# A change to a kernel

A Trainium2 kernel in raw Bass. Each change is traced through the code before it is run; then its result is given, and at the end why.

## The inputs

From the reference program:

~~~python
D_MODEL = 1024
BATCH = 1
SEQ = 256
DEPTH = 1
N_HEADS = 8
HEAD_DIM = 64
ATTN_WIDTH = N_HEADS * HEAD_DIM
IDX_HEADS = 8
IDX_DIM = 64
TOPK_MAX = 256
Q_BLOCK = 128
CONV_CH = 512
CONV_WIDTH = 31
D_FF = -(-8 * D_MODEL // (3 * 256)) * 256
N_MOD = 6
EPS = 1e-6
CHUNK = 64
N_MEM = 256
ROPE_THETA = 10000.0
NEG = -1e30
A_HEADS = 4
A_DK = 64
A_DV = 2 * A_DK
A_QK_W = A_HEADS * 2 * A_DK
A_WIDTH = A_HEADS * A_DV
B_HEADS = 8
B_DH = 64
B_WIDTH = B_HEADS * B_DH
B_LEFT_CHUNKS = 8
B_MAX_REL = 256
X_HEADS = 4
X_DH = D_MODEL // X_HEADS
D_FF_2 = -(-(8 * D_MODEL) // (3 * 256)) * 256
OFF_QA = 0
OFF_KA = OFF_QA + A_QK_W
OFF_VA = OFF_KA + A_QK_W
OFF_QB = OFF_VA + A_WIDTH
OFF_KB = OFF_QB + B_WIDTH
OFF_VB = OFF_KB + B_WIDTH
OFF_GA = OFF_VB + B_WIDTH
OFF_GB = OFF_GA + D_MODEL
IN_COLS = OFF_GB + D_MODEL
_drawn_inputs = setup_inputs
def setup_inputs(seed=0):
    out = dict(first_inputs(seed))
    for name, value in second_inputs(seed + 1).items():
        if name != "x":
            out[name + "_2"] = value
    return out
def setup_inputs(seed=0):
    import zlib
    import numpy as np
    out = dict(_drawn_inputs(seed))
    spreads = {}
    factors = {'norm_mix_g': 4.509,
     'b_dw': 6.16,
     'conv_ln_g': 8.0,
     'conv_ln_b': 8.0,
     'norm_ffn_g': 7.095,
     'lam_q1_2': 8.0,
     'lam_k1_2': 3.133,
     'rel_bias_2': 7.682,
     'norm_cross_g_2': 8.0,
     'norm_mem_g_2': 7.19,
     'lam_q2_2': 3.784,
     'lam_k2_2': 2.764,
     'norm_ffn_g_2': 8.0}
    for name, (base, spread) in spreads.items():
        noise = np.random.default_rng([zlib.crc32(name.encode()), seed]).standard_normal(out[name].shape)
        drawn = base * np.exp(spread * noise) if base else spread * noise
        out[name] = __import__('jax').numpy.asarray(drawn.astype(out[name].dtype))
    for name, factor in factors.items():
        out[name] = (out[name] * factor).astype(out[name].dtype)
    return out
~~~

## The kernel

This version passes the check below. Parts that the changes do not touch are left out, as marked.

~~~python
from contextlib import ExitStack
import concourse.bass as bass
from concourse import mybir
from concourse.alu_op_type import AluOpType as ALU
F32 = mybir.dt.float32
F32R = mybir.dt.float32r
ACT = mybir.ActivationFunctionType
AX_X = mybir.AxisListType.X
P = 128
SEQ = 256
TT = SEQ // P
D = 1024
KD = D // P
W = 512
# ... lines 15 to 26 left out
BLK = 2048
PIECE = 1024
RAW = 4
RING = 4
IN1 = 5192
IN2 = 5120
C_Q, C_K, C_V, C_QI, C_KI, C_WI, C_U, C_GA, C_GB = 0, 512, 1024, 1536, 2048, 2112, 2120, 3144, 4168
# ... lines 34 to 36 left out
IN1_COLS = (C_U, C_U + W, C_QI, C_Q, C_K, C_V, C_GA, C_GA + W, C_GB, C_GB + W)
IN2_COLS = (E_QB, E_KB, E_QA, E_KA, E_VB)
def constants(np):
# ... lines 40 to 43 left out
    parts["half"] = np.full((P, KD), -0.5)
# ... lines 45 to 52 left out
    cos, sin = np.cos(ang).astype(np.float32), np.sin(ang).astype(np.float32)
    parts["cos"] = np.concatenate([cos, cos], 1).reshape(TT, P, 64).transpose(1, 0, 2).reshape(P, TT * 64)
    parts["sin"] = np.concatenate([-sin, sin], 1).reshape(TT, P, 64).transpose(1, 0, 2).reshape(P, TT * 64)
    at, n = {}, 0
    for name, a in parts.items():
# ... lines 58 to 64 stand in the diff
P_PA, U_PA = 41, 11
P_PC, U_PC = 45, 13
P_OUT1, U_OUT1 = 49, 15
P_FI1, U_FI1 = 57, 17
P_FO1, U_FO1 = 101, 17
# ... lines 70 to 80 left out
P_END = 277
def block_of(p):
    return (p // 2, p % 2) if p <= P_SMALL else (1 + (p - 1) // 2, (p - 1) % 2)
def pair_blocks(b):
    pairs = [q for p in (P_FI1, P_FI2) for q in range(block_of(p)[0], block_of(p)[0] + 2 * NSLAB_FF + 2)]
# ... lines 86 to 97 stand in the diff
    0, 8, 16, 24, 32, 40, 48, 52, 56, 60, 61
V_ROWS = V_ADA + 48
FILL = (2,) + (1,) * 14 + (0,)
ADA_AT = (0, 1, 2, 7, 8, 9, 10, 11)
MIXED = (("h", E_VA), ("k", W), ("h", E_GA), ("h", E_GA + W), ("h", E_GB), ("h", E_GB + W), ("v", 0))
# ... lines 103 to 106 left out
LOOP_PIECES = sum(FILL2)
AHEAD_PIECES = 4 + sum(AHEAD2)
A1_TAPS = (1,) + (9,) * 10 + (7,)
LATE_TILES = {11: 1, 12: 1, 13: 1, 14: 1, 15: 3}
def filled(n, fill=FILL):
    return sum(fill[:max(n, 0)])
def build(nc, a, out):
# ... lines 114 to 126 left out
    raw = sb("raw_weights", [P, RAW, BLK])
    w_hi = sb("w_hi", [P, RING, PIECE], F32R)
    w_lo = sb("w_lo", [P, RING, PIECE], F32R)
# ... lines 130 to 139 left out
    f_h1 = sb("feature_rows_early", [P, KD, SEQ], at=f_at)
# ... lines 141 to 151 left out
    def C(name, lo=0, hi=None):
        c0, c1 = cols[name]
        return const[:, c0 + lo:(c1 if hi is None else c0 + hi)]
# ... lines 155 to 204 left out
    y2_rows = z[:, :, W:2 * W]
    k_rows = mem_v = z[:, :, E_QB:E_QB + D]
    merged = z[:, :, 0:D]
    bank = [nc.alloc_psum_tensor(f"bank{i}", [P, W], F32) for i in range(8)]
    def S(name):
        return nc.alloc_semaphore(name)
    raw_landed = [S(f"raw_landed{i}") for i in range(RAW)]
    second_landed = [S(f"second_half_landed{i}") for i in range(RAW)]
    hi_ready, lo_ready, piece_used = S("hi_ready"), S("lo_ready"), S("piece_used")
    acc_free = [S("acc0_free"), S("acc1_free")]
    acc_done = S("acc0_done")
    small_landed = S("small_landed")
    late_landed = S("late_landed")
    final_landed = S("final_landed")
    ada_landed = [S("ada_landed0"), S("ada_landed1")]
    ada_start_landed = [S(f"ada_start_landed{n}") for n in range(8)]
    ada_step = S("ada_step")
    nt = {k: S("norm_" + k) for k in ("sumsq", "mean", "rstd", "rows0", "rows1", "turned", "feat_act",
                                      "feat_dve", "hi", "lo")}
    out_done = S("out_done")
    class Named:
        def __init__(self):
            self.made = {}
        def __getitem__(self, name):
            if name not in self.made:
                self.made[name] = S(name)
            return self.made[name]
    sem = Named()
    FAMILIES = [("attention", ("a1_", "b_", "d_", "x_"),
                 {n: (16, 16, 8, 8) for n in ("scores", "turned", "pT", "pv")}
                 | {"negmax": (0, 0, 0, 8), "max": (16, 16, 16, 8), "exp": (16, 16, 16, 8), "bias": (16, 8, 0, 0), "recip": (1, 1, 16, 2)}),
                ("projection", ("m1_", "m2_", "m3_"),
                 {n: (4, 4, 4) for n in ("merged", "merged_turned", "hi", "lo")}),
# ... lines 238 to 248 left out
    def after(tag, name, value):
        _, tags, counts = family(tag)
        base = sum(counts[name][:tags.index(tag)]) if name in counts else 0
# ... lines 252 to 260 left out
    w2 = {n: a[n].rearrange("o k n -> (o k) n") for n in (
        "w_in", "w_attn_proj", "w_conv_proj", "w_out", "w_ffn_in", "w_ffn_out", "w_ada",
# ... lines 263 to 275 left out
    def ada_count(slab):
        return 8 * slab - sum(pe_tiles(n) for n in range(min(2 * slab, 8)))
# ... lines 278 to 285 left out
    def _(sp):
        sp.dma_start(c_cols[:], a["c"].rearrange("o (k p) -> p (o k)", p=P), allow_slow_non_contiguous=True).then_inc(sem["c_landed"], 16)
        early = cols["half"][1]
        sp.dma_start(const[:, 0:early], const_dram[:, 0:early]).then_inc(sem["const_landed"], 16)
# ... lines 290 to 293 left out
        for name, r, n in rows:
            sp.dma_start(vec_rows[r:r + n, :], a[name].rearrange("o (k p) -> (o k) p", p=P)).then_inc(small_landed, 16)
        sp.dma_start(tap_rows[:], a["w_dw"].rearrange("o t i c -> (o t i) c")).then_inc(small_landed, 16)
        sp.wait_ge(*ada_signal(1))
        sp.dma_start(x[:], a["x"].rearrange("o (t p) d -> p (o t) d", p=P)).then_inc(sem["x_landed"], 16)
# ... lines 299 to 308 stand in the diff
            elif wide == "pair":
                dst = dst.rearrange("p (k h n) -> p k h n", k=4, h=2)
                sp.dma_start(dst[:, :, 1, :], src[1]).then_inc(second_landed[b % RAW], 16)
                dst, src = dst[:, :, 0, :], src[0]
            elif wide == "long":
                dst = dst.rearrange("p (k n) -> p k n", k=2)
                if pair_blocks(b):
                    sp.dma_start(dst[:, 1, :], src[:, 1, :]).then_inc(second_landed[b % RAW], 16)
# ... lines 317 to 319 left out
            sp.dma_start(dst, src).then_inc(raw_landed[b % RAW], 16)
        for j in range(2):
            sp.wait_ge(*ada_signal(6 + j))
            load(j, slab_src(w2["w_in"], 4 * j, IN1_COLS[0]))
        load(2, w2["w_in"].rearrange("(k p) n -> p k n", p=P)[:, :, C_KI:C_U], "small")
        load(3, slab_src(w2["w_in"], 0, IN1_COLS[1]))
        sp.dma_start(const[:, early:], const_dram[:, early:]).then_inc(sem["shapes_landed"], 16)
        load(4, slab_src(w2["w_in"], 4, IN1_COLS[1]))
        for s, c in enumerate(IN1_COLS[2:]):
            for j in range(2):
                load(5 + 2 * s + j, slab_src(w2["w_in"], 4 * j, c))
        sp.dma_start(final_g[:], a["norm_final_g"].partition_broadcast(P)).then_inc(final_landed, 16)
        for n, name in enumerate(("lam_q1_2", "lam_k1_2", "lam_q2_2", "lam_k2_2")):
            sp.dma_start(lam[:, n, :], a[name].rearrange("o d -> (o d)").partition_broadcast(P)).then_inc(late_landed, 16)
        b = 21
        for c in range(2):
            load(b + c, slab_src(w2["w_attn_proj"], 0, c * W))
        for c in range(2):
            load(b + 2 + c, slab_src(w2["w_conv_proj"], 0, c * W))
        b = 25
        for j in range(4):
            load(b + j, slab_src(w2["w_out"], 4 * (j // 2), (j % 2) * W))
        def load_ff(b, win, wout):
            for j in range(2):
                load(b + j, pair_src(win, 4 * j, 0), "pair")
            with sp.Fori(0, 5) as i:
# ... lines 346 to 351 left out
            with sp.Fori(0, 2) as i:
                for j in range(4):
                    load(b + 3 + j, v[:, bass.ds(i * 8 + (6 + 2 * j), 2), :], "long", i, 8)
        sp.wait_ge(sem["conv_lo"], 2)
        sp.dma_start(mem_rows[:], a["mem_2"].rearrange("o (t p) d -> p (o t) d", p=P)).then_inc(sem["mem_landed"], 16)
        load_ff(29, w2["w_ffn_in"], w2["w_ffn_out"])
        rb = a["rel_bias_2"].rearrange("o h r -> (o h) r")
        sp.wait_ge(sem["mem_turned"], 4)
        sp.wait_ge(sem["mem_sumsq"], TT)
        src = bass.AP(tensor=rb.tensor, offset=rb.offset + 1 + P, ap=[[1, P], [2 * SEQ + 1, HEADS], [1, SEQ]])
        sp.dma_start(rel_rows[:], src).then_inc(sem["rel_landed"], 16)
        for j in range(2):
            load(62 + j, slab_src(w2["w_ckv_2"], 4 * j, 0))
        for s, c in enumerate(IN2_COLS):
            for j in range(2):
                load(64 + 2 * s + j, slab_src(w2["w_in_2"], 4 * j, c))
        for m, (kind, c) in enumerate(MIXED):
            for j in range(2):
                load(74 + 2 * m + j, slab_src(w2["w_in_2" if kind == "h" else "w_ckv_2"], 4 * j, c + D * (kind == "v")))
        for n, name in ((88, "w_up_b_2"), (90, "w_up_a_2")):
            for c in range(2):
                load(n + c, slab_src(w2[name], 0, c * W))
        for j in range(4):
            load(92 + j, slab_src(w2["w_out_2"], 4 * (j // 2), (j % 2) * W))
        sp.wait_ge(sem["final1_done"], TT)
        sp.dma_start(final_g[:], a["norm_final_g_2"].partition_broadcast(P)).then_inc(final_landed, 16)
        for c in range(2):
            load(96 + 3 * c, slab_src(w2["w_ckv_2"], 4 * c, D + W))
            for j in range(2):
                load(97 + 3 * c + j, slab_src(w2["w_cq_2"], 4 * j, c * W))
        for j in range(4):
            load(102 + j, slab_src(w2["w_co_2"], 4 * (j // 2), (j % 2) * W))
        load_ff(106, w2["w_gate_up_2"], w2["w_down_2"])
        for t in range(TT):
            for c in range(2):
                cs = slice(c * W, (c + 1) * W)
                sp.wait_ge(sem["result"], 2 * t + c + 1)
                sp.dma_start(out.rearrange("o (t p) d -> p (o t) d", p=P)[:, t, cs], x[:, t, cs]).then_inc(out_done, 16)
        sp.wait_ge(out_done, 16 * TT * 2)
    @block.gpsimd
    def _(pool):
# ... lines 393 to 395 left out
        def ada_block(n):
            if n == 10:
                pool.wait_ge(ada_step, ada_count(4) + 1)
            elif n == 11:
                pool.wait_ge(ada_step, ada_count(4) + 4)
                pool.wait_ge(sem["vec_turned"], 1)
# ... lines 402 to 409 stand in the diff
            pool.wait_ge(nt["mean"], n + 1)
            pool.tensor_tensor(stat[:, 4:6], stat[:, 2:4], C("half", 0, 2), ALU.pow).then_inc(nt["rstd"], 1)
        for n in range(8):
            ada_block(n)
        pool.wait_ge(sem["const_landed"], 16)
# ... lines 415 to 417 left out
        pool.wait_ge(raw_landed[0], 16)
        for n in range(8, 10):
            ada_block(n)
        gate_bias(2, g_mix)
        for n in range(10, 12):
            ada_block(n)
        pool.wait_ge(nt["lo"], 4 * F_OF[N_H1] + 4)
        for n in range(12, 14):
# ... lines 426 to 432 stand in the diff
        pool.tensor_tensor(stat[:, 62:64], stat[:, 60:62], C("half", 0, TT), ALU.pow).then_inc(sem["ln_rstd"], 1)
        rstd(N_H2)
        pool.wait_ge(nt["lo"], 4 * F_OF[N_H2] + 4)
        for n in range(20, 24):
            ada_block(n)
        pool.wait_ge(sem["mem_mean"], 1)
        pool.tensor_tensor(stat[:, 52:54], stat[:, 50:52], C("half", 0, TT), ALU.pow).then_inc(sem["mem_rstd"], 1)
# ... lines 440 to 442 left out
        pool.tensor_tensor(stat[:, 24:32], stat[:, 16:24], C("half", 0, 8), ALU.pow).then_inc(sem["sub_rstd"], 1)
        rstd(N_CR)
        rstd(N_F2)
        for t in range(TT):
            pool.wait_ge(sem["final2_mean"], t + 1)
            pool.tensor_tensor(stat[:, 6 + t:7 + t], stat[:, 4 + t:5 + t], C("half", 0, 1), ALU.pow)\
                .then_inc(sem["final2_rstd"], 1)
    @block.tensor
    def _(pe):
        def mm3(ps, kt, t, hi, lo, wh, wl, start, stop):
            ts = slice(t * P, (t + 1) * P)
            pe.matmul(ps, hi[:, kt, ts], wh, start=start, stop=False)
            pe.matmul(ps, hi[:, kt, ts], wl, start=False, stop=False)
# ... lines 456 to 473 stand in the diff
                if j == 0 and freed_by is not None:
                    pe.wait_ge(*freed_by)
                elif j == 0 and u >= 2 and hidden is None:
                    pe.wait_ge(acc_free[t], (u - (pair is None) if free is None else free) + i * 2)
# ... lines 478 to 488 stand in the diff
        def slab(p, u, i=0, norm=None, counted=True):
            for j in range(4):
                piece(p + j, u, j, 4, i, 0, norm, counted=counted)
        def turn(n, src):
            for g in range(4):
# ... lines 494 to 496 left out
                for kk in range(2):
                    kt = 2 * g + kk
                    for t in range(TT):
                        last = pe.transpose(bank[4 + g][:, kk * SEQ + t * P:kk * SEQ + (t + 1) * P],
# ... lines 501 to 513 left out
        def turn4(b0, src_cols, src, done, n=CG):
            for g in range((n + 1) // 2):
                for kk in range(min(2, n - 2 * g)):
                    c = src_cols + (2 * g + kk) * P
                    for t in range(TT):
                        last = pe.transpose(bank[b0 + g][:, kk * SEQ + t * P:kk * SEQ + (t + 1) * P],
# ... lines 520 to 562 left out
        pe.wait_ge(lo_ready, P_SMALL + 1)
        pe.wait_ge(sem["mod_copied"], 1)
        pe.wait_ge(sem["vec_copied"], 2)
        sm_hi = w_hi[:, P_SMALL % RING, 0:KD * SMALL].rearrange("p (k n) -> p k n", k=KD)
        sm_lo = w_lo[:, P_SMALL % RING, 0:KD * SMALL].rearrange("p (k n) -> p k n", k=KD)
        out = bank[2 * (U_SMALL % 2)][0:SMALL, 0:SEQ]
        for kt in range(KD):
# ... lines 570 to 573 left out
        last.then_inc(piece_used, 1)
        def reduce_gate(step, slot, b):
            pe.wait_ge(ada_step, step)
            for c in range(2):
                last = pe.matmul(bank[b + c][:], ones, ada_acc[:, slot + c, :], start=True, stop=True)
# ... lines 579 to 586 left out
        def logits(n0, n1):
            for n in range(n0, n1):
# ... lines 589 to 592 left out
                half = slice(64 * (h % 2), 64 * (h % 2) + 64)
                pe.matmul(bank[4 + n % 2][:, 0:keys], qiT[half, h // 2, t * P:(t + 1) * P], kiT[half, 0:keys],
# ... lines 595 to 598 left out
        for s in range(1, 6):
            for j in range(4):
                piece(P_IN1 + 4 * s + j, U_IN1 + s, j, 4)
# ... lines 602 to 643 left out
        def attention(tag, q, k, v_cols, pv_banks, between, first, beside=lambda n: None):
            def scores(n):
                h, t = STEPS[n]
                keys = P * (t + 1)
                half = slice(64 * (h % 2), 64 * (h % 2) + 64)
                if n >= 3:
                    pe.wait_ge(*after(tag, "max", n - 2))
                pe.matmul(score_bank(n)[:, 0:keys], q[half, h // 2, t * P:(t + 1) * P], k[half, h // 2, 0:keys],
# ... lines 652 to 681 left out
        def gate_pieces(n):
            for j in range(max(filled(n), 2), filled(n + 1)):
                piece(P_IN1 + 24 + j, U_IN1 + 6 + j // 4, j % 4, 4, pair=1)
# ... lines 685 to 700 left out
        def last_modulation(scores):
            scores(0)
            scores(1)
            piece(P_IN1 + 24, U_IN1 + 6, 0, 4, pair=1, free=U_IN1 + 5)
            evicted(5)
            piece(P_IN1 + 25, U_IN1 + 6, 1, 4, pair=1)
# ... lines 707 to 710 left out
        def half_columns(p, u, c, ready, kbase):
            for j in range(2):
                piece(p + 2 * c + j, u + c, j, 2, 0, kbase, None, ready)
        def turn_merged(tag, half):
            pe.wait_ge(*after(tag, "merged", TT * (half + 1)))
            for g in (2 * half, 2 * half + 1):
                for kk in range(2):
                    kt = 2 * g + kk
                    for t in range(TT):
                        last = pe.transpose(bank[4 + g][:, kk * SEQ + t * P:kk * SEQ + (t + 1) * P],
                                            z[:, t, kt * P:(kt + 1) * P], ident)
                last.then_inc(event(tag, "merged_turned"), 1)
        def conv_columns(c):
            for j in range(2):
                piece(P_PC + 2 * c + j, U_PC + c, j, 2, ready=(sem["conv_lo"], j + 1), hi=conv_hi, lo=conv_lo)
# ... lines 726 to 744 left out
        def project(p, u, tag, turned=False, meanwhile=None):
            for c in range(2):
                for j in range(2):
                    piece(p + 2 * c + j, u + c, j, 4, 0, 0, None, after(tag, "lo", j + 1))
                if c == 0:
                    turn_merged(tag, 1)
            for t in range(TT):
                for n in range(4):
# ... lines 753 to 761 stand in the diff
                        kt = 2 * j + kk
                        last = mm3(bank[2 * ((u + c) % 2) + t][:], kt, t, a_hi, a_lo, wh[:, kk, :], wl[:, kk, :],
                                   False, kt == KD - 1)
                    if t:
                        last.then_inc(piece_used, 1)
# ... lines 767 to 780 left out
        def feed_forward(p, u, norm, tag, gate_slot=None, last_one=False):
            def turn_hidden(s, wait, i=0):
                pe.wait_ge(*after(tag, "hidden", wait + i * 4))
                for kk in range(2):
                    for t in range(TT):
                        last = pe.transpose(bank[4 + s % 2][:, kk * SEQ + t * P:kk * SEQ + (t + 1) * P],
                                            ff_hid[:, t, kk * P:(kk + 1) * P], ident)
# ... lines 788 to 791 left out
            with pe.Fori(0, 5) as i:
                for s in (1, 2):
                    for j in range(4):
                        piece(p + 4 * s + j, u + s, j, 4, i, hidden=after(tag, "hidden", TT * (s - 1)), counted=False)
                        if j == 1:
# ... lines 797 to 803 stand in the diff
                    for c in range(2):
                        o = pe.matmul(bank[out_bank(t, c)][:], lhs[:, kt, ts], w[:, c * W:(c + 1) * W],
                                      start=(kt == 0 and n == 0), stop=(kt == KF - 1 and n == 2))
                if then is not None:
                    o.then_inc(then, count)
            split = KF - RING
# ... lines 810 to 816 stand in the diff
                output(kt, 0, piece_used)
            for kt in range(2, split):
                if kt == 5 and not last_one:
                    pe.wait_ge(*after(tag, "hidden_lo", NSLAB_FF))
                    pe.wait_ge(sem["mem_landed"], 16)
                    for g in range(4):
                        for kk in range(2):
                            c = 2 * g + kk
                            for t in range(TT):
                                last = pe.transpose(bank[4 + g][:, kk * SEQ + t * P:kk * SEQ + (t + 1) * P],
                                                    mem_rows[:, t, c * P:(c + 1) * P], ident)
                        last.then_inc(sem["mem_turned"], 1)
                if kt == 2:
                    turn_hidden(NSLAB_FF - 1, TT * NSLAB_FF)
# ... lines 831 to 842 stand in the diff
                else:
                    output(kt, 0)
            for kt in range(split, KF):
                output(kt, 1, piece_used)
        feed_forward(P_FI1, U_FI1, N_H2, "f1_", 4)
        for j in range(4):
            if j == 3:
                turn_x(lambda t, k1: (sem["final1_done"], t + 1))
            piece(P_K0 + j, U_K0, j, 4, hi=mem_hi, lo=mem_lo, freed_by=(acc_free[0], U_K0))
# ... lines 852 to 879 left out
        def mixed_piece(j):
            hi, lo = (a_hi, a_lo) if MIXED[j // 4][0] == "h" else (mem_hi, mem_lo)
            piece(P_IN2 + 20 + j, U_IN2 + 5 + j // 4, j % 4, 4, pair=1, hi=hi, lo=lo,
# ... lines 883 to 898 left out
        def d_scores(n):
            h, t = DS[n]
            keys = P * (t + 1)
            for c in range(2):
# ... lines 903 to 905 left out
                half = slice(64 * c, 64 * c + 64)
                last = pe.matmul(bank[D_BANKS[m % len(D_BANKS)]][:, 0:keys], qaT[half, h, t * P:(t + 1) * P],
                                 kaT[half, h, 0:keys], start=True, stop=True)
# ... lines 909 to 953 left out
        def value_piece(j):
            piece(P_V1 + j + 4 * (j // 2), U_V1, j, 4, hi=mem_hi, lo=mem_lo, pair=0, free=U_OUT2 + 1)
        def turn_q(half, b):
            for g in range(2):
                for kk in range(2):
                    kt = 4 * half + 2 * g + kk
                    for t in range(TT):
                        last = pe.transpose(bank[b + g][:, kk * SEQ + t * P:kk * SEQ + (t + 1) * P],
# ... lines 962 to 975 left out
        def x_scores(n):
# ... lines 977 to 982 left out
            for kk in range(2):
                last = pe.matmul(bank[4 + n % 2][:, 0:SEQ], qxT[:, 2 * h + kk, t * P:(t + 1) * P],
                                 mem_kT[:, 2 * h + kk, :], start=(kk == 0), stop=(kk == 1))
# ... lines 986 to 1016 left out
        turn_merged("m3_", 0)
        x_values(len(DS) - 1)
        project(P_CO, U_CO, "m3_", True)
        feed_forward(P_FI2, U_FI2, N_F2, "f2_", last_one=True)
    @block.scalar
# ... lines 1022 to 1039 stand in the diff
            for t in range(TT):
                if pieces_ahead and t in pieces_ahead:
                    conv(*pieces_ahead[t])
                if done is not None:
                    act.wait_ge(*done(t))
                act.activation(junk[:, t, :], src[:, t, :], ACT.Square, accum_out=stat[:, t:t + 1])\
                    .then_inc(nt["sumsq"], 1)
        def rows1(n, src, dst):
            act.wait_ge(nt["rstd"], n + 1)
            act.wait_ge(nt["sumsq"], TT * (n + 1))
            act.activation(dst[:, 1, :], src[:, 1, :], ACT.Copy, scale=stat[:, 5:6]).then_inc(nt["rows1"], 1)
        def features(n, f, gain, shift, first=None):
            fi = F_OF[n]
            def affine(g):
                act.wait_ge(nt["turned"], 4 * fi + g + 1)
                for kk in range(2):
                    kt = 2 * g + kk
                    last = act.activation(f[:, kt, :], bank[4 + g][:, kk * SEQ:(kk + 1) * SEQ], ACT.Identity,
                                          scale=gain[:, kt:kt + 1], bias=shift[:, kt:kt + 1])
                last.then_inc(nt["feat_act"], 1)
            def rounded(g):
                act.wait_ge(nt["feat_dve" if g % 2 else "feat_act"], 2 * fi + g // 2 + 1)
                act.activation(a_hi[:, 2 * g:2 * g + 2, :], f[:, 2 * g:2 * g + 2, :], ACT.Copy).then_inc(nt["hi"], 1)
# ... lines 1063 to 1069 left out
        def features_x(n, gain):
            fi = F_OF[n]
            for g in range(4):
                act.wait_ge(nt["turned"], 4 * fi + g + 1)
                for kk in range(2):
                    kt = 2 * g + kk
                    last = act.activation(a_hi[:, kt, :], bank[4 + g][:, kk * SEQ:(kk + 1) * SEQ], ACT.Copy,
                                          scale=gain[:, kt:kt + 1])
                last.then_inc(nt["hi"], 1)
        def copy_pair(done, n, dst, b, copied):
            act.wait_ge(done, n)
            act.activation(dst, two(b), ACT.Copy).then_inc(copied, 1)
# ... lines 1082 to 1088 left out
        features(N_H1, f_h1, gain1, modT[:, 0:8], P_FIRST)
        def slab_out(p, u, c, func, i=0, pair=None, scaled=False):
            for t in range(TT):
                if t == 0:
                    act.wait_ge(acc_done, u + 1 + i * 2)
                else:
                    act.wait_ge(piece_used, p + 1 + i * 8)
                act.activation(z[:, t, bass.ds(i * (2 * W) + c, W)] if not isinstance(i, int) else z[:, t, c:c + W],
                               bank[2 * (u % 2 if pair is None else pair) + t][:], func,
                               scale=stat[:, 4 + t:5 + t] if scaled else 1.0).then_inc(acc_free[t], 1)
        def softmax_exp(tag, n):
# ... lines 1100 to 1104 left out
            act.activation(p_work[:, n % 2, 0, 0:keys], s_work[:, n % 2, 0, 0:keys], ACT.Exp, scale=-1.0,
                           bias=stat[:, 32 + n % 2:33 + n % 2], accum_out=stat[:, 36 + t * 8 + h:37 + t * 8 + h])\
                .then_inc(event(tag, "exp"), 1)
        def project_slabs(p, u, n):
            for s in range(n):
# ... lines 1110 to 1124 left out
                act.activation(z[:, 0, IN2_COLS[s]:IN2_COLS[s] + W], bank[2 * ((u + s) % 2)][:], ACT.Copy,
                               scale=stat[:, 4:5]).then_inc(acc_free[0], 1)
        def relu(n0, n1):
            for n in range(n0, n1):
# ... lines 1129 to 1132 left out
                act.activation(relu_t[:, n % 2, 0:keys], bank[4 + n % 2][:, 0:keys], ACT.Relu, scale=DH ** -0.5)\
# ... lines 1134 to 1138 left out
        slab_out(P_FIRST + 3, U_FIRST, IN1_COLS[0], ACT.Copy)
        conv(P_SMALL + 4)
        for t in range(TT):
            act.wait_ge(piece_used, P_SMALL + 1)
            act.activation(kiT[0:SMALL, t * P:(t + 1) * P], bank[2 * (U_SMALL % 2)][0:SMALL, t * P:(t + 1) * P], ACT.Copy)\
                .then_inc(acc_free[t], 1)
        for s in range(1, 6):
            for k in range(4):
                conv(P_IN1 + 4 * s + 4 + k)
# ... lines 1148 to 1169 left out
            slab_out(P_IN1 + 4 * s + 3, U_IN1 + s, IN1_COLS[s], ACT.Sigmoid if s == 1 else ACT.Copy)
        def softmax_steps(tag, between, weights, started, beside=lambda n: None):
            for n in range(started, 1):
                softmax_exp(tag, n)
            for n, (h, t) in enumerate(STEPS):
# ... lines 1175 to 1181 left out
                act.activation(pT[:, n % 2, 0:t + 1, :], bank[6][:, 0:P * (t + 1)].rearrange("p (k n) -> p k n", k=t + 1),
                               ACT.Copy).then_inc(event(tag, "pT"), 1)
# ... lines 1184 to 1193 left out
        for g in range(2):
            act.wait_ge(sem["y1_turned"], g + 1)
            act.activation(a_hi[:, 2 * g:2 * g + 2, :], two(6 + g), ACT.Copy).then_inc(sem["y1_hi"], 1)
# ... lines 1197 to 1208 left out
        for g in range(CG):
            last = act.activation(conv_in[:, g, 0:SEQ], conv_out[:, g, :], ACT.Silu,
                                  scale=vt[:, V_CLG + g:V_CLG + g + 1], bias=vt[:, V_CLB + g:V_CLB + g + 1])
# ... lines 1212 to 1218 left out
        def merged_hi(tag, half):
            for g in (2 * half, 2 * half + 1):
                act.wait_ge(*after(tag, "merged_turned", g + 1))
                act.activation(a_hi[:, 2 * g:2 * g + 2, :], two(4 + g), ACT.Copy).then_inc(event(tag, "hi"), 1)
# ... lines 1223 to 1243 left out
        def feed_forward(p, u, tag, following, scaled=False):
            def silu(s, i=0):
                act.wait_ge(piece_used, p + 4 * s + 4 + i * 8)
                for t in range(TT):
                    act.activation(ff_act[:, t, :], bank[2 * ((u + s) % 2) + t][:, 0:GW], ACT.Silu,
                                   scale=stat[:, 4 + t:5 + t] if scaled else 1.0)\
                        .then_inc(event(tag, "silu"), 1)
            def hidden_hi(s, dst, i=0):
                act.wait_ge(*after(tag, "hidden_turned", s + 1 + i * 2))
                act.activation(dst, two(4 + s % 2), ACT.Copy).then_inc(event(tag, "hidden_hi"), 1)
# ... lines 1254 to 1293 left out
        for t in range(TT):
            act.wait_ge(*((piece_used, P_K0 + 4) if t else (acc_done, U_K0 + 1)))
            act.activation(k0_rows[:, t, :], bank[2 * (U_K0 % 2) + t][:], ACT.Copy, scale=stat[:, 52 + t:53 + t])\
# ... lines 1297 to 1305 left out
        def mixed_slab_out(m):
# ... lines 1307 to 1310 left out
            for t in range(TT):
                if t == 0:
                    act.wait_ge(acc_done, U_IN2 + 5 + m + 1)
                else:
                    act.wait_ge(piece_used, P_IN2 + 20 + 4 * m + 4)
                scale = stat[:, 52 + t:53 + t] if kind in "kv" else stat[:, 4 + t:5 + t]
                act.activation(z[:, t, dst:dst + W], bank[2 + t][:], ACT.Copy, scale=scale).then_inc(acc_free[t], 1)
        def mixed_weights(n):
            conv(P_IN2 + 24 + filled(n, AHEAD2), AHEAD2[n])
        def keys_out(n):
            if n in TURN_AT:
                g = TURN_AT.index(n)
                act.wait_ge(sem["t2"], 7 + g)
                act.activation(kaT[:, g, :], bank[6][:, SEQ:2 * SEQ], ACT.Copy).then_inc(sem["t2_copied_act"], 1)
        softmax_steps("b_", mixed_out, mixed_weights, 2, keys_out)
        def d_exp(n):
# ... lines 1327 to 1330 left out
            for c in range(2):
                k = 2 * (n % 2) + c
                act.activation(p_work[:, n % 2, c, 0:keys], s_work[:, n % 2, c, 0:keys], ACT.Exp, scale=-1.0,
# ... lines 1334 to 1336 left out
        for n in range(8):
# ... lines 1338 to 1346 left out
            act.activation(pT[:, n % 2, 0:n % 2 + 1, :], bank[6][:, 0:keys].rearrange("p (k n) -> p k n", k=n % 2 + 1),
                           ACT.Copy).then_inc(event("d_", "pT"), 1)
        mixed_out(24)
        conv(P_IN2 + 20 + AHEAD_PIECES, LOOP_PIECES + 4 - AHEAD_PIECES)
        for g in range(2):
            act.wait_ge(sem["y2_turned"], 1 + g)
            act.activation(a_hi[:, 2 * g:2 * g + 2, :], two(6 + g), ACT.Copy).then_inc(sem["y2_hi"], 1)
        def gate_sigmoid(c0, half=None):
            for c in (c0, c0 + W) if half is None else (c0 + half * W,):
# ... lines 1356 to 1367 left out
        for g in range(2):
            act.wait_ge(sem["ya_feat"], g + 1)
            act.activation(a_hi[:, 4 + 2 * g:6 + 2 * g, :], f_u[:, 2 * g:2 * g + 2, :], ACT.Copy).then_inc(sem["y2_hi"], 1)
# ... lines 1371 to 1382 left out
        def query_out(c):
            act.wait_ge(acc_done, (U_CQ1 if c else U_CQ) + 1)
            act.activation(qx_rows[:, 0, c * W:(c + 1) * W], bank[2][:], ACT.Copy, scale=stat[:, 4:5])\
# ... lines 1386 to 1391 left out
        act.activation(mem_v[:, 0, W:2 * W], bank[0][:], ACT.Copy, scale=stat[:, 52:53]).then_inc(acc_free[0], 1)
        conv(P_CQ1 + 3)
        def x_exp(n):
# ... lines 1395 to 1398 left out
            act.activation(p_work[:, n % 2, 0, :], bank[4 + n % 2][:, 0:SEQ], ACT.Exp, scale=1.0 / 16,
# ... lines 1400 to 1404 left out
        for n in range(8):
# ... lines 1406 to 1410 left out
            act.activation(pT[:, n % 2, :, :], bank[6 + n % 2][:, 0:SEQ].rearrange("p (k n) -> p k n", k=2), ACT.Copy)\
# ... lines 1412 to 1425 left out
        for t in range(TT):
            for c in range(2):
                act.wait_ge(acc_free[t], U_FI2 + c + 1)
                act.activation(xs_u[:, t, c * W:(c + 1) * W], x[:, t, c * W:(c + 1) * W], ACT.Square, scale=1.0 / 32,
                               accum_out=stat[:, 2 * t + c:2 * t + c + 1]).then_inc(sem["final2_squares"], 1)
    @block.vector
# ... lines 1432 to 1442 stand in the diff
        def two(b):
            return bank[b][:].rearrange("p (k n) -> p k n", k=2)
        def mean(n):
            dve.wait_ge(nt["sumsq"], TT * (n + 1))
            dve.tensor_scalar(stat[:, 2:4], stat[:, 0:2], 1.0 / D, EPS, ALU.mult, ALU.add).then_inc(nt["mean"], 1)
# ... lines 1448 to 1450 left out
        def features(n, f, gain, shift, first=None):
            fi = F_OF[n]
            def affine(g):
                dve.wait_ge(nt["turned"], 4 * fi + g + 1)
                for kk in range(2):
                    kt = 2 * g + kk
                    last = dve.tensor_scalar(f[:, kt, :], bank[4 + g][:, kk * SEQ:(kk + 1) * SEQ], gain[:, kt:kt + 1],
                                             shift[:, kt:kt + 1], ALU.mult, ALU.add)
                last.then_inc(nt["feat_dve"], 1)
            def residue(g):
                dve.wait_ge(nt["hi"], 4 * fi + g + 1)
                ks = slice(2 * g, 2 * g + 2)
                dve.tensor_tensor(a_lo[:, ks, :], f[:, ks, :], a_hi[:, ks, :], ALU.subtract).then_inc(nt["lo"], 1)
# ... lines 1464 to 1475 left out
        def features_x(n, gain, p, pieces, second=None):
            fi = F_OF[n]
            for g in range(4):
                dve.wait_ge(nt["hi"], 4 * fi + g + 1)
                for kk in range(2):
                    kt = 2 * g + kk
                    last = dve.scalar_tensor_tensor(out=a_lo[:, kt, :], in0=bank[4 + g][:, kk * SEQ:(kk + 1) * SEQ],
                                                    scalar=gain[:, kt:kt + 1], in1=a_hi[:, kt, :],
                                                    op0=ALU.mult, op1=ALU.subtract)
                last.then_inc(nt["lo"], 1)
# ... lines 1486 to 1492 left out
        def ada_ops(k0, slab, slot, k1=None):
            for k in range(k0, k0 + 2 if k1 is None else k1):
# ... lines 1495 to 1499 left out
                if k == 0:
                    o = dve.tensor_scalar(slot, w, c, None, ALU.mult)
                else:
                    dve.wait_ge(ada_step, ada_count(slab) + k - (pe_tiles(n - 1) if slab < 4 and k >= 4 else 0))
                    o = dve.scalar_tensor_tensor(out=slot, in0=w, scalar=c, in1=slot, op0=ALU.mult, op1=ALU.add)
# ... lines 1505 to 1520 left out
        dve.tensor_tensor(modT[:, 0:16], bank[2][:, 0:16], vt[:, V_ADA:V_ADA + 16], ALU.add).then_inc(sem["mod_copied"], 1)
        dve.wait_ge(sem["mod_copied"], 1)
        dve.scalar_tensor_tensor(out=gain1[:], in0=modT[:, 8:16], scalar=1.0, in1=vt[:, V_MIX:V_MIX + 8],
                                 op0=ALU.add, op1=ALU.mult).then_inc(sem["gains"], 1)
        dve.wait_ge(sem["gains"], 1)
        features(N_H1, f_h1, gain1, modT[:, 0:8], P_FIRST)
        def rope(i, op):
# ... lines 1528 to 1542 left out
            else:
                dve.wait_ge(sem["rope_cos"], i + 1)
                dve.tensor_tensor(heads, heads, turned, ALU.add).then_inc(sem["rope_sum"], 1)
        def lambda_dots():
            dve.wait_ge(late_landed, 64)
            for c in range(2):
                dve.tensor_tensor_reduce(tmp_rows[:, 0, c * DH:(c + 1) * DH], lam[:, 2 * c, :], lam[:, 2 * c + 1, :],
                                         1.0, 0.0, ALU.mult, ALU.add, stat[:, 54 + c:55 + c]).then_inc(sem["lam_dots"], 1)
        def lambda_sum():
            dve.wait_ge(sem["lam_exp"], 1)
            dve.scalar_tensor_tensor(out=stat[:, 58:59], in0=stat[:, 56:57], scalar=0.8 - 0.6, in1=stat[:, 57:58],
                                     op0=ALU.add, op1=ALU.subtract).then_inc(sem["lambda"], 1)
        def band_step(n):
# ... lines 1556 to 1559 left out
            if t == 0:
                if n >= 2:
                    dve.wait_ge(*after("b_", "max", n - 1))
                dve.scalar_tensor_tensor(out=bias_t[:, h % 2, :], in0=rel_rows[:, h, ::-1], scalar=8.0, in1=C("chunk"),
                                         op0=ALU.mult, op1=ALU.add).then_inc(event("b_", "bias"), 1)
# ... lines 1565 to 1568 left out
            dve.tensor_tensor_reduce(s_work[:, n % 2, 0, 0:keys], score_bank(n)[:, 0:keys], bias_t[:, h % 2, SEQ - keys:],
                                     -DH ** -0.5, 3e38, ALU.add, ALU.min, stat[:, 32 + n % 2:33 + n % 2])\
                .then_inc(event("b_", "max"), 1)
        def project_slabs(p, u, n):
            for s in range(n):
# ... lines 1574 to 1590 left out
                dve.wait_ge(piece_used, p + 4 * s + 4)
# ... lines 1592 to 1603 left out
        def index_scores(n0, n1):
            dve.wait_ge(sem["shapes_landed"], 16)
            for n in range(n0, n1):
# ... lines 1607 to 1611 left out
                add = C("causal", SEQ - keys) if h == 0 else score[:, t, 0:keys]
                dve.scalar_tensor_tensor(out=score[:, t, 0:keys], in0=relu_t[:, n % 2, 0:keys], scalar=wi_s[:, t, h:h + 1],
                                         in1=add, op0=ALU.mult, op1=ALU.add).then_inc(sem["score_step"], 1)
        taps_done = [0]
        def conv_taps(n):
            for m in range(taps_done[0], min(taps_done[0] + n, CG * TAPS)):
                g, k = m % CG, m // CG
                if k == 0:
                    dve.tensor_scalar(conv_out[:, g, :], conv_in[:, g, 0:SEQ], taps[:, g, 0:1],
                                      vt[:, V_BDW + g:V_BDW + g + 1], ALU.mult, ALU.add).then_inc(sem["conv_done"], 1)
                else:
                    dve.wait_ge(sem["conv_done"], m - CG + 1)
                    dve.scalar_tensor_tensor(out=conv_out[:, g, :], in0=conv_in[:, g, k:k + SEQ], scalar=taps[:, g, k:k + 1],
                                             in1=conv_out[:, g, :], op0=ALU.mult, op1=ALU.add).then_inc(sem["conv_done"], 1)
# ... lines 1626 to 1640 left out
        def top_mask(t):
# ... lines 1642 to 1648 left out
            dve.tensor_tensor(row, row, C("causal", SEQ - keys), ALU.add).then_inc(sem["top_step"], 1)
# ... lines 1650 to 1708 left out
        def selected_bias(n):
# ... lines 1710 to 1713 left out
            dve.scalar_tensor_tensor(out=bias_t[:, n % 2, 0:keys], in0=C("rel", SEQ - keys), scalar=2.0 ** -(h + 1),
                                     in1=score[:, t, 0:keys], op0=ALU.mult, op1=ALU.add).then_inc(event("a1_", "bias"), 1)
# ... lines 1716 to 1771 left out
        def gated_second(p2, u, c_b, tag, ready=None, last=None):
            for c in range(2):
# ... lines 1774 to 1776 left out
                for t in range(TT):
# ... lines 1778 to 1781 left out
                    dve.tensor_tensor(z[:, t, c * W:(c + 1) * W], z[:, t, c * W:(c + 1) * W],
                                      z[:, t, c_b + c * W:c_b + (c + 1) * W], ALU.add).then_inc(event(tag, "merged"), 1)
# ... lines 1784 to 1787 left out
        def merged_lo(tag, half):
            for g in (2 * half, 2 * half + 1):
                dve.wait_ge(*after(tag, "hi", g + 1))
                dve.tensor_tensor(a_lo[:, 2 * g:2 * g + 2, :], two(4 + g), a_hi[:, 2 * g:2 * g + 2, :], ALU.subtract)\
                    .then_inc(event(tag, "lo"), 1)
        def residual(t, c, b, gate, done):
# ... lines 1794 to 1801 left out
            dve.tensor_tensor(xs, src, xs, ALU.add).then_inc(done, 1)
# ... lines 1803 to 1823 left out
        dve.tensor_scalar(stat[:, 60:62], bank[5][:, 0:TT], EPS, None, ALU.add).then_inc(sem["ln_var"], 1)
# ... lines 1825 to 1843 left out
        dve.scalar_tensor_tensor(out=stat[:, 2:4], in0=d_stat[:, 28:30], scalar=EPS, in1=d_stat[:, 30:32],
                                 op0=ALU.add, op1=ALU.add).then_inc(nt["mean"], 1)
# ... lines 1846 to 1848 left out
        dve.scalar_tensor_tensor(out=gain2[:], in0=modT[:, 32:40], scalar=1.0, in1=vt[:, V_FFN:V_FFN + 8],
                                 op0=ALU.add, op1=ALU.mult).then_inc(sem["gains"], 1)
# ... lines 1851 to 1855 left out
        def final_half(t):
            dve.wait_ge(sem["final2_squares"], 2 * t + 2)
            dve.tensor_scalar(stat[:, 4 + t:5 + t], stat[:, 2 * t:2 * t + 1], stat[:, 2 * t + 1:2 * t + 2], EPS,
                              ALU.add, ALU.add).then_inc(sem["final2_mean"], 1)
# ... lines 1860 to 1990 left out
        for t in range(TT):
            for h in range(4):
                ps = bank[t][:, h * P:(h + 1) * P]
# ... lines 1994 to 2003 left out
        dve.tensor_scalar(stat[:, 16:24], d_stat[:, 20:28], 1.0 / P, EPS, ALU.mult, ALU.add).then_inc(sem["sub_mean"], 1)
# ... lines 2005 to 2034 left out
        def query_out(p, c):
            dve.wait_ge(piece_used, p + 4)
# ... lines 2037 to 2044 left out
        dve.wait_ge(piece_used, P_CQ1)
# ... lines 2046 to 2102 left out
~~~

## The check

Each version is built for the chip and then run in the instruction-level simulator with its race detector on. The run must end, and the outputs must be finite and agree with the reference within bounds. A version can fail by a data race, a semaphore race, a deadlock, NaN or inf, wrong values, a read of memory that it has not written, or a refusal by the build. The simulator fills memory that was never written with NaN and refuses most reads of bytes that still belong to an earlier tile.

## Change 1, to the kernel above

~~~diff
--- before.py
+++ after.py
@@ -58,7 +58,7 @@
         at[name] = (n, n + a.shape[1])
         n += a.shape[1]
     return np.ascontiguousarray(np.concatenate(list(parts.values()), 1).astype(np.float32)), at
-NATIVE_FIRST, NATIVE_LAST = 25, 34
+ADDED = tuple(range(25, 35))
 P_FIRST, U_FIRST = 0, 0
 P_SMALL, U_SMALL = 4, 1
 P_IN1, U_IN1 = 1, 1
@@ -86,12 +86,12 @@
     return sum(q <= b and q % RAW == b % RAW for q in pairs) if b in pairs else 0
 def last_piece_of(b):
     return 2 * b + (b < 2)
-def native(p):
-    return NATIVE_FIRST <= p <= NATIVE_LAST
-def split_count(p):
-    return p - min(max(p - NATIVE_FIRST, 0), NATIVE_LAST + 1 - NATIVE_FIRST)
-def slot_freed(p):
-    return max(q for q in range(p) if not native(q) and split_count(q) == split_count(p) - RING) + 1
+def added(p):
+    return p in ADDED
+def added_count(p):
+    return sum(q < p for q in ADDED)
+def residue_count(p):
+    return p - added_count(p)
 N_H1, N_H2, N_FINAL1, N_M2, N_CR, N_F2, N_FINAL2 = range(7)
 F_OF = {N_H1: 0, N_H2: 1, N_M2: 2, N_CR: 3, N_F2: 4}
 V_MIX, V_FFN, V_MIX2, V_CROSS, V_MEM, V_FFN2, V_CLG, V_CLB, V_BDW, V_SUB, V_ADA = \
@@ -299,10 +299,10 @@
         def load(b, src, wide=None, i=0, step=0):
             if b >= RAW:
                 q = last_piece_of(b - RAW)
-                if native(q):
-                    sp.wait_ge(piece_used, q + 1)
-                else:
-                    sp.wait_ge(lo_ready, split_count(q) + 1 + i * step)
+                if added(q):
+                    sp.wait_ge(sem["negated"], added_count(q) + 1)
+                if not added(q) or not added(q - 1):
+                    sp.wait_ge(lo_ready, residue_count(q) + (not added(q)) + i * step)
             dst = raw[:, b % RAW, :]
             if wide == "small":
                 dst = dst[:, 0:KD * SMALL].rearrange("p (k n) -> p k n", k=KD)
@@ -402,8 +402,6 @@
                 pool.wait_ge(*ada_signal(9))
             elif n >= 12:
                 pool.wait_ge(ada_step, ada_count(n // 2 - 1) + 4 * (n % 2 + 1))
-            if n == 17:
-                pool.wait_ge(piece_used, NATIVE_LAST + 1)
             pool.dma_start(ada_buffer(n).rearrange("p (k n) -> p k n", k=4),
                            slab_src(w2["w_ada"], 4 * (n % 2), (n // 2) * W)).then_inc(ada_signal(n)[0], 16)
         def rstd(n):
@@ -426,7 +424,15 @@
             ada_block(n)
         pool.wait_ge(sem["wi_turned"], 1)
         pool.dma_start(kiT[DH:2 * DH, :], kiT[0:DH, :]).then_inc(sem["ki_doubled"], 16)
-        for n in range(14, 20):
+        for n in range(14, 18):
+            ada_block(n)
+        for p in ADDED:
+            s, j = (p - P_IN1) // 4, (p - P_IN1) % 4
+            pool.wait_ge(sem["negated"], added_count(p) + 1)
+            pool.dma_start(w_lo[:, p % RING, :].rearrange("p (k n) -> p k n", k=2),
+                           w2["w_in"].rearrange("(k p) n -> p k n", p=P)[:, 2 * j:2 * j + 2, IN1_COLS[s]:IN1_COLS[s] + W],
+                           accum_op=ALU.add).then_inc(sem["added"], 16)
+        for n in range(18, 20):
             ada_block(n)
         gate_bias(5, g_ffn)
         pool.wait_ge(sem["ln_var"], 1)
@@ -456,18 +462,17 @@
             return pe.matmul(ps, lo[:, kt, ts], wh, start=False, stop=stop)
         def piece(p, u, j, n, i=0, kbase=0, norm=None, ready=None, hidden=None, pair=None, counted=True, free=None,
                   hi=a_hi, lo=a_lo, freed_by=None):
-            if native(p):
-                b, half = block_of(p)
-                pe.wait_ge(raw_landed[b % RAW], 16 * (b // RAW + 1))
+            if added(p):
+                pe.wait_ge(sem["added"], 16 * (added_count(p) + 1))
             else:
-                pe.wait_ge(lo_ready, split_count(p) + 1 + i * 8)
+                pe.wait_ge(lo_ready, residue_count(p) + 1 + i * 8)
             if norm is not None:
                 pe.wait_ge(nt["lo"], 4 * F_OF[norm] + j + 1)
             if ready is not None:
                 pe.wait_ge(*ready)
             if j == 0 and hidden is not None:
                 pe.wait_ge(hidden[0], hidden[1] + i * 4)
-            slot = split_count(p) % RING
+            slot = p % RING
             wh = w_hi[:, slot, :].rearrange("p (k n) -> p k n", k=2)
             wl = w_lo[:, slot, :].rearrange("p (k n) -> p k n", k=2)
             for t in range(TT):
@@ -478,11 +483,7 @@
                 for kk in range(2):
                     kt = 2 * j + kk
                     ps = bank[2 * (u % 2 if pair is None else pair) + t][:]
-                    if native(p):
-                        w = raw[:, b % RAW, half * PIECE + kk * W:half * PIECE + (kk + 1) * W]
-                        last = pe.matmul(ps, f_h1[:, kt, t * P:(t + 1) * P], w, start=(kt == 0), stop=(kt == 2 * n - 1))
-                    else:
-                        last = mm3(ps, kbase + kt, t, hi, lo, wh[:, kk, :], wl[:, kk, :], kt == 0, kt == 2 * n - 1)
+                    last = mm3(ps, kbase + kt, t, hi, lo, wh[:, kk, :], wl[:, kk, :], kt == 0, kt == 2 * n - 1)
                 if t == 0 and j == n - 1 and counted:
                     last.then_inc(acc_done, 1)
             last.then_inc(piece_used, 1)
@@ -753,9 +754,9 @@
                     c, j = n // 2, 2 + n % 2
                     q = p + 4 + n
                     if t == 0:
-                        pe.wait_ge(lo_ready, split_count(q) + 1)
+                        pe.wait_ge(lo_ready, residue_count(q) + 1)
                         pe.wait_ge(*after(tag, "lo", j + 1))
-                    slot = split_count(q) % RING
+                    slot = q % RING
                     wh = w_hi[:, slot, :].rearrange("p (k n) -> p k n", k=2)
                     wl = w_lo[:, slot, :].rearrange("p (k n) -> p k n", k=2)
                     for kk in range(2):
@@ -797,7 +798,7 @@
                             turn_hidden(s - 1, TT * s, i)
             p += 4 * NSLAB_FF
             def output(kt, t, then=None, count=1):
-                slot = split_count(p + kt) % RING
+                slot = (p + kt) % RING
                 wh, wl = w_hi[:, slot, :], w_lo[:, slot, :]
                 ts = slice(t * P, (t + 1) * P)
                 for n, (lhs, w) in enumerate(((f_hi, wh), (f_hi, wl), (f_lo, wh))):
@@ -810,7 +811,7 @@
             pe.wait_ge(*after(tag, "hidden", TT * (NSLAB_FF - 1)))
             pe.wait_ge(*after(tag, "hidden_lo", 1))
             for kt in range(2):
-                pe.wait_ge(lo_ready, split_count(p + kt) + 1)
+                pe.wait_ge(lo_ready, residue_count(p + kt) + 1)
                 output(kt, 1)
             pe.wait_ge(*after(tag, "hidden", TT * NSLAB_FF))
             for kt in range(2):
@@ -831,12 +832,12 @@
                 if kt == 16 and gate_slot is not None:
                     pe.wait_ge(sem["mem_lo"], 4)
                     reduce_gate(ada_count(12), gate_slot, 6).then_inc(sem["ada_reduced"], 1)
-                pe.wait_ge(lo_ready, split_count(p + kt) + 1)
+                pe.wait_ge(lo_ready, residue_count(p + kt) + 1)
                 pe.wait_ge(*after(tag, "hidden_lo", kt // 2 + 1))
                 output(kt, 0)
                 output(kt, 1, piece_used)
             for kt in range(split, KF):
-                pe.wait_ge(lo_ready, split_count(p + kt) + 1)
+                pe.wait_ge(lo_ready, residue_count(p + kt) + 1)
                 pe.wait_ge(*after(tag, "hidden_lo", kt // 2 + 1))
                 if kt == KF - 1:
                     output(kt, 0, acc_done, 2)
@@ -1022,18 +1023,19 @@
     def _(act):
         def conv(p, n=1, i=0):
             for q in range(p, p + n):
-                if native(q):
-                    continue
                 b, half = block_of(q)
-                slot = split_count(q) % RING
+                slot = q % RING
                 act.wait_ge(raw_landed[b % RAW], 16 * (b // RAW + 1) + i * 16)
                 if pair_blocks(b):
                     act.wait_ge(second_landed[b % RAW], 16 * pair_blocks(b) + i * 16)
                 if q >= RING:
-                    act.wait_ge(piece_used, slot_freed(q) + i * 8)
+                    act.wait_ge(piece_used, q - RING + 1 + i * 8)
                 m = KD * SMALL if q == P_SMALL else PIECE
                 act.activation(w_hi[:, slot, 0:m], raw[:, b % RAW, half * PIECE:half * PIECE + m], ACT.Copy)\
                     .then_inc(hi_ready, 1)
+                if added(q):
+                    act.activation(w_lo[:, slot, :], raw[:, b % RAW, half * PIECE:(half + 1) * PIECE], ACT.Copy, scale=-1.0)\
+                        .then_inc(sem["negated"], 1)
         def two(b):
             return bank[b][:].rearrange("p (k n) -> p k n", k=2)
         def sumsq(n, src, junk, done=None, pieces_ahead=None):
@@ -1432,11 +1434,11 @@
     def _(dve):
         def conv(p, n=1, i=0):
             for q in range(p, p + n):
-                if native(q):
+                if added(q):
                     continue
                 b, half = block_of(q)
-                slot = split_count(q) % RING
-                dve.wait_ge(hi_ready, split_count(q) + 1 + i * 8)
+                slot = q % RING
+                dve.wait_ge(hi_ready, q + 1 + i * 8)
                 m = KD * SMALL if q == P_SMALL else PIECE
                 dve.tensor_tensor(w_lo[:, slot, 0:m], raw[:, b % RAW, half * PIECE:half * PIECE + m],
                                   w_hi[:, slot, 0:m], ALU.subtract).then_inc(lo_ready, 1)
~~~

### Trace

1. The diff, hunk by hunk.
 - Constants: the native range 25..34 becomes `ADDED`, and `added_count`/`residue_count` replace `split_count`/`slot_freed`.
 - SP `load`: the reuse wait on `raw` goes to `negated` and/or `lo_ready`.
 - Pool `ada_block`: `if n == 17: pool.wait_ge(piece_used, NATIVE_LAST + 1)` goes away.
 - Pool body: `range(14, 20)` is split at 18, with ten accumulating DMAs into `w_lo` between, semaphore `added`.
 - PE `piece`: added pieces wait on `added` and use `mm3`; slot is `p % RING`.
 - PE `project`, `output`: renamed counts and slots.
 - ACT `conv`: every piece writes `w_hi`; added pieces also write `w_lo = -raw`, inc `negated`.
 - DVE `conv`: skips added pieces, waits on `hi_ready` at `q + 1`.

2. Counts. `hi_ready` rises once per piece, so DVE's `q + 1` is exact. `lo_ready` skips 25..34: piece 24 is count 25, piece 35 has residue_count 25 and waits 26, piece 36 waits 27. In the feed-forward loops no added piece occurs, so `i * 8` stays right for both semaphores. Counts agree.

3. Does `raw` get overwritten early? For b=17, q=26, added, and 25 is added: wait `negated >= 2`. ACT issues hi(25), neg(25), hi(26), neg(26) in FIFO order, and DVE does not read that block. For b=21, q=34: wait 10. For b=22, q=36: `lo_ready >= 27`, which is piece 36 itself. For b=16, q=24: 25. Every reader of the old block is covered.

4. Are the ring slots safe? Piece 25 uses slot 1, held before by 21; ACT waits `piece_used >= 22`. ACT's write of `w_lo` there follows PE's last read. Piece 29 waits `piece_used >= 26`, and PE's piece 25 has waited `added >= 16`, so the DMA has landed. Piece 35 (slot 3, after 31): DVE waits `hi_ready >= 36`, and ACT had waited `piece_used >= 32`. The chain closes.

5. Are the added bytes right? For p=25: s=6, j=0, k tiles 0..1, `IN1_COLS[6]` = C_GA. For p=28: j=3, tiles 6..7. For p=33: s=8, j=0, C_GB; p=34: j=1. Block 13 is loaded by `load(5 + 2*4 + 0)` with that slab, so hi and residue match. -round(w) + w is the same residue DVE formed. Each DMA waits `negated >= added_count(p)+1`, so ACT's write precedes it.

6. Is the accumulating DMA legal? It is issued from GpSimd; the Trainium skill's DMA page makes accumulate and cast SWDGE-only, and an f32r destination counts as a cast. Both belong to that path, so the engine is right. Whether the builder objects to the two combined, the Trainium skill does not say. Each DMA names distinct bytes, and different slots or a piece-use chain separate the ten.

7. Several of these DMAs share `added`. Could DMA 26's early increments fill DMA 25's count? PE waits `added >= 16`, then 32. Pool can issue the DMA for 26 without waiting for 25's completion, so increments of two in-flight DMAs mix on one semaphore, the hazard that the same page warns of. Against that, `raw_landed` is kept per slot in this kernel, while `small_landed` is waited only as a total. SWDGE posts from all 16 engines; whether one context's later DMA can post ahead per engine is the question, and semaphore writes on one engine are ordered after all its earlier writes, but engines are independent. This is a possible fault, depending on how the detector treats one issuing queue.

8. The removed wait. Block 17 had waited for `piece_used >= 35`, since natives read `f_h1`. `piece` now reads `a_hi`, `a_lo`, so `f_h1` is no longer read by pieces; its remaining reader is the rounding and residue of N_H1, finished before `nt["lo"]`, which Pool waited for ahead of block 12. That closes the overlay.

9. Pool's order and progress. The adds stand behind `ada_block(14..17)`. Block 17 waits `ada_step >= ada_count(7) + 8`, that is, all eight tiles of modulation slab 7 consumed. When does DVE do those? The calls to `ada_ops` are left out. The printed evidence is `ADA_AT = (0, 1, 2, 7, 8, 9, 10, 11)`, eight steps, with `ada_ops` taking two tiles per call by default: sixteen tiles, two slabs.

10. Which two slabs? In the passing code block 17 (tiles 4..7 of slab 8) could not be issued before piece 34. `FILL` gives filled(8)=9, so piece 34 (j=9) falls in `gate_pieces(8)`. If the calls were slabs 8 and 9, the third call (step 2) would take tiles 4,5 of slab 8, needing block 17 and so piece 34, while PE's later scores need DVE's `max` of later steps: the passing code would hang. If slabs 7 and 8, steps 0, 1, 2, 7 finish slab 7 and steps 8..11 take slab 8, which fits block 17 behind piece 34. If 6 and 7, slab 7 ends at step 11. Either aligned reading puts the end of slab 7 at step 7 or later.

11. Following that on the new code. PE in `last_modulation`: `scores(0)`, `scores(1)`, then piece 25, which waits `added >= 16`. Pool must first pass block 17, so needs slab 7 done. DVE reaches step 7 only with scores 2..7 in PSUM, and PE issues those after piece 25. PE waits for Pool, Pool for DVE, DVE for PE. Before the change piece 25 waited on `raw_landed` and `acc_free`, neither of them raised by Pool.

12. Could the cycle be open? If DVE finished slab 7 before attention, or in step 0 with only scores 0 and 1, the adds would run and PE proceed. The deciding lines are left out.

13. Weighing: slots, counts, bytes and overlays close. The new dependency of piece 25 on Pool's progress through modulation blocks 14..17 is the most serious, and if slab 7 is consumed during attention it stops every schedule. The shared `added` semaphore and the accumulate into f32r are lesser risks. The forecast is a deadlock, with uncertainty from the unprinted DVE calls.

Verdict before the run: it deadlocks (chance of passing: 27 in 100).

### Result

The version failed with a semaphore race.

~~~text
SemaphoreRace: PE (I-1202) waits for semaphore $156 added >= 16, which can be met by Pool (I-606) (incremented it to 16) and also by Pool (I-608) (incremented it to 32): on hardware the wait may pass after either.
~~~

## Trying a fix

Step 7 found it. PE I-1202 is piece 25's wait for `added` >= 16; Pool I-606 is the add for piece 25 and I-608 that for piece 26. A wait in Pool between successive adds orders their increments and needs no further semaphore.

~~~diff
--- before.py
+++ after.py
@@ -430,4 +430,6 @@
             s, j = (p - P_IN1) // 4, (p - P_IN1) % 4
             pool.wait_ge(sem["negated"], added_count(p) + 1)
+            if added_count(p):
+                pool.wait_ge(sem["added"], 16 * added_count(p))
             pool.dma_start(w_lo[:, p % RING, :].rearrange("p (k n) -> p k n", k=2),
                            w2["w_in"].rearrange("(k p) n -> p k n", p=P)[:, 2 * j:2 * j + 2, IN1_COLS[s]:IN1_COLS[s] + W],
~~~

Each add is now issued only after the previous add's 16 increments, so every later increment is ordered after those that PE counted, for all ten pieces. Pool waits only on its own issued transfer, so the new wait closes no cycle. The message's increments to 16 and 32 suggest that Pool got past block 17, which weakens the deadlock forecast. What remains is an error in the accumulated values or a hidden data race. Chance of passing: 85 in 100.

The patched version passed the check.

The run bears out the forecast: the race is gone, no fault hidden by it appears, and Pool's order does not deadlock (the patched version was not run on a chip). The patch cures the fault with more order than PE needs: adds into different ring slots can no longer overlap. One semaphore for each slot, as in `raw_landed`, with PE's counts changed to match, would likely keep that overlap; no run shown tested it.

## Why change 1 failed

A count proves one DMA landed only if later increments are ordered after the wait or after the counted increments; the Trainium skill's DMA page reports stale reads where two in-flight DMAs share a semaphore. Before the change piece 25 waited on `raw_landed[b % RAW]`, one semaphore per raw slot, and the next load into that slot waited on `piece_used` for piece 26. On a chip PE could multiply by a residue not yet added.

The trace in hindsight. Step 7 found the fault, then left it as "a possible fault, depending on how the detector treats one issuing queue". Its own sentence "engines are independent" answers the question: nothing is ordered across engines, even for DMAs from one queue. Step 4's "has waited `added >= 16`, so the DMA has landed" is false for the same reason: that count may come in part from piece 26's DMA. The "piece-use chain" of step 6 and the closed slots of step 13 rest on it.

Steps 9 to 11 built a deadlock on an assumed placement of the `ada_ops` calls, and step 13 ranked it first. The patched version keeps `for n in range(14, 18):` before the adds and ends its run, so that cycle does not exist. Step 11's "PE waits for Pool, Pool for DVE, DVE for PE" is therefore false, and step 12 was right that the cycle could be open. The `ada_ops` calls, which are left out, would show whether step 10's aligned readings or step 11's account of DVE's progress went wrong.

Step 6's doubt about combining the accumulate with the cast into `w_lo` also falls: the build accepts that DMA, and the values pass.

To carry over. When several DMAs increment one semaphore and a consumer waits for a partial count, check whether something orders the increments that the wait does not count after that wait or after the increments that it counts; if not, the partial wait is unsound.
